# A change to a kernel

A Trainium2 kernel in raw Bass. Each change is traced through the code before it is run; then its result is given, and at the end why.

## The inputs

From the reference program:

~~~python
D_MODEL = 1024
BATCH = 1
SEQ = 1024
DEPTH = 1
CHUNK = 64
Q_BLOCK = 128
SGU_CHUNK = 128
HEAD_DIM = 64
D_ATTN = D_MODEL // 2
N_ATTN_HEADS = D_ATTN // HEAD_DIM
D_SGU = D_MODEL // 2
SGU_GROUP_DIM = 64
N_SGU_GROUPS = D_SGU // SGU_GROUP_DIM
D_MIX = D_ATTN + D_SGU
D_IN = 3 * D_ATTN + N_ATTN_HEADS + 2 * D_SGU
D_FF = -(-8 * D_MODEL // (3 * 256)) * 256
EPS = 1e-6
D_MIX_2 = D_MODEL
SC_WIDTH = D_MIX_2 // 4
SC_GROUPS = 4
SC_KERNEL = 3
GDN_WIDTH = D_MIX_2 // 2
GDN_HEADS = 4
GDN_HEAD_DIM = GDN_WIDTH // GDN_HEADS
GDN_CONV = 4
GDN_CHUNK = 64
SB_WIDTH = D_MIX_2 - SC_WIDTH - GDN_WIDTH
SB_HEADS = 4
SB_HEAD_DIM = SB_WIDTH // SB_HEADS
SB_BLOCK = 128
D_FF_2 = 256 * ((8 * D_MODEL // 3 + 255) // 256)
FFN_CONV = 3
NORM_EPS = 1e-6
SPLIT_SIZES = (SC_WIDTH, SC_WIDTH, SC_WIDTH,
               GDN_WIDTH, GDN_WIDTH, GDN_WIDTH, GDN_WIDTH, GDN_HEADS, GDN_HEADS,
               SB_WIDTH, SB_WIDTH, SB_WIDTH)
_drawn_inputs = setup_inputs
def setup_inputs(seed=0):
    out = dict(first_inputs(seed))
    for name, value in second_inputs(seed + 1).items():
        if name != "x":
            out[name + "_2"] = value
    return out
def setup_inputs(seed=0):
    import zlib
    import numpy as np
    out = dict(_drawn_inputs(seed))
    spreads = {}
    factors = {'sgu_ln_g': 3.972,
     'sgu_ln_b': 8.0,
     'w_gdn_norm_2': 8.0,
     'w_norm_ffn_2': 4.312,
     'w_norm_final_2': 2.784}
    for name, (base, spread) in spreads.items():
        noise = np.random.default_rng([zlib.crc32(name.encode()), seed]).standard_normal(out[name].shape)
        drawn = base * np.exp(spread * noise) if base else spread * noise
        out[name] = __import__('jax').numpy.asarray(drawn.astype(out[name].dtype))
    for name, factor in factors.items():
        out[name] = (out[name] * factor).astype(out[name].dtype)
    return out
~~~

## The kernel

This version passes the check below. Parts that the changes do not touch are left out, as marked.

~~~python
from contextlib import ExitStack
import concourse.bass as bass
from concourse import mybir
ALU = mybir.AluOpType
ACT = mybir.ActivationFunctionType
AX = mybir.AxisListType.X
F32 = mybir.dt.float32
F32R = mybir.dt.float32r
P = 128
S = 1024
D = 1024
NT = S // P
KD = D // P
HALF = 512
# ... lines 15 to 19 left out
RING = 4
FF = 2816
FI = FF // 256
HA = 8
# ... lines 24 to 27 left out
def setup(nc, ctx, a):
    m = Machine()
    m.nc, m.ctx, m.a = nc, ctx, a
    m.at = lambda name, shape, off, dt=F32: nc.alloc_sbuf_tensor_at(name, shape, dt, offset=BASE + int(off * KB))
    m.psum = [ctx.enter_context(nc.psum_tensor(f"bank{b}", [P, HALF], F32)) for b in range(NB)]
    m.xt_hi = m.at("xt_hi", [P, KD, S], 32, F32R)
    m.xt_lo = m.at("xt_lo", [P, KD, S], 64, F32R)
    m.w_raw = m.at("w_raw", [P, RING, HALF], 96)
    m.w_hi = m.at("w_hi", [P, RING, HALF], 104, F32R)
    m.w_lo = m.at("w_lo", [P, RING, HALF], 112, F32R)
    m.ident = m.at("ident", [P, P], 200)
# ... lines 39 to 42 left out
    m.eps = m.at("eps", [P, 1], 206.0625)
    m.loaded = [ctx.enter_context(nc.semaphore(f"slice_loaded{u}")) for u in range(RING)]
    m.hi_done = ctx.enter_context(nc.semaphore("slice_hi_done"))
    m.split = ctx.enter_context(nc.semaphore("slice_split"))
    m.used = ctx.enter_context(nc.semaphore("slice_used"))
    m.slices = 0
    m.norms = m.turns = 0
# ... lines 50 to 56 stand in the diff
    m.norm_hi = m.sem("norm_hi")
    m.norm_lo = m.sem("norm_lo")
    m.dve_step = m.sem("dve_step")
    m.act_step = m.sem("act_step")
    m.dve_steps = m.act_steps = 0
    return m
ROW = {"mix_norm_g": 0, "out_norm_g": 8, "ffn_norm_g": 16, "w_norm_mix_2": 24, "w_norm_ffn_2": 32,
       "b_s": 40, "w_sconv_2": 48, "w_gdn_conv_2": 54, "w_gdn_norm_2": 102}
# ... lines 65 to 103 stand in the diff
        if name == "dve":
            m.dve_steps += 1
            n = m.dve_steps
        else:
            m.act_steps += 1
            n = m.act_steps
        ins.then_inc(sem, 1)
        eng.wait_ge(sem, n)
    return step
def chunk_products(m, pe, base, chunk, token_major, wait_bank=None):
    for k in range(KD):
        u = k % RING
        pe.wait_ge(m.split, base + k + 1)
        for b in range(NB):
            if k == 0 and wait_bank is not None:
                wait_bank(b)
            if token_major:
                col, tok = slice(0, HALF), slice(b * P, (b + 1) * P)
                pairs = [(m.xt_hi, m.w_hi), (m.xt_hi, m.w_lo), (m.xt_lo, m.w_hi)]
                pairs = [(x[:, k, tok], w[:, u, col]) for x, w in pairs]
            else:
                h, n = b // 4, b % 4
                col, tok = slice(n * P, (n + 1) * P), slice(h * HALF, (h + 1) * HALF)
                pairs = [(m.w_hi, m.xt_hi), (m.w_hi, m.xt_lo), (m.w_lo, m.xt_hi)]
                pairs = [(w[:, u, col], x[:, k, tok]) for w, x in pairs]
            for i, (lhs, rhs) in enumerate(pairs):
                mm = pe.matmul(m.psum[b][:, :], lhs, rhs, start=k == 0 and i == 0, stop=k == KD - 1 and i == 2)
            if b == NB - 1:
                mm.then_inc(m.used, 1)
            elif k == KD - 1:
                mm.then_inc(m.bank_done, 1)
def wait_chunk_bank(m, eng, base, chunk, b):
    if b == NB - 1:
# ... lines 137 to 170 stand in the diff
                act.activation(m.xt_hi[:, k, h * HALF:(h + 1) * HALF], m.psum[i % NB][:, :], ACT.Identity,
# ... lines 172 to 180 stand in the diff
                ins.then_inc(m.norm_scaled, 1)
            for i in range(2 * KD):
                h, k = i // KD, i % KD
                dve.wait_ge(m.norm_hi, 16 * turns + i + 1)
                tok = slice(h * HALF, (h + 1) * HALF)
                dve.scalar_tensor_tensor(m.xt_lo[:, k, tok], m.psum[i % NB][:, :],
                                         m.cols[:, gcol + k:gcol + k + 1], m.xt_hi[:, k, tok].bitcast(F32),
                                         ALU.mult, ALU.subtract).then_inc(m.norm_lo, 1)
        @block.tensor
        def _(pe):
            for i in range(2 * KD):
                h, k = i // KD, i % KD
                if k == 0:
                    pe.wait_ge(m.norm_scaled, NT * turns + 4 * (h + 1))
                if i >= NB:
                    pe.wait_ge(m.norm_lo, 16 * turns + i + 1 - NB)
                for j in range(4):
                    mm = pe.transpose(m.psum[i % NB][:, j * P:(j + 1) * P],
                                      dst(4 * h + j, k * P, (k + 1) * P), m.ident[:, :])
                mm.then_inc(m.norm_turned, 1)
    m.norms += 1
    m.turns += 1
def start_stage(m, x_sb, w_s_raw, w_sT):
    nc, a = m.nc, m.a
    rows = m.at("vector_rows", [P, 3, P], 176)
    in_x, in_rows = m.sem("in_x"), m.sem("in_rows")
    made, masked, turned, cols_done = m.sem("made"), m.sem("masked"), m.sem("vec_turned"), m.sem("cols_done")
    in_ws = m.sem("in_ws")
# ... lines 209 to 214 stand in the diff
                v = a[name]
                flat = v.rearrange("a b -> (a b)") if len(v.shape) == 2 else v.rearrange("a b c -> (a b c)")
                n = flat.shape[0] // P
                sp.dma_start(rows[ROW[name]:ROW[name] + n, 0, :],
                             flat.rearrange("(r p) -> r p", p=P)).then_inc(in_rows, 16)
            f = a["w_ffn_conv_2"].rearrange("a b c -> (a b c)").rearrange("(r p) -> r p", p=P)
# ... lines 221 to 228 stand in the diff
            pool.memset(m.ident[:, :], 0.0).then_inc(made, 1)
            pool.memset(m.causal[:, :], 0.0).then_inc(made, 1)
            pool.memset(m.sel[:, :, :], 0.0).then_inc(made, 1)
            pool.memset(m.zero[:, :], 0.0).then_inc(made, 1)
            pool.memset(m.eps[:, :], EPS).then_inc(made, 1)
# ... lines 234 to 236 left out
            pool.affine_select(out=m.ident[:, :], in_=m.ident[:, :], compare_op=ALU.not_equal, fill=1.0,
# ... lines 238 to 244 left out
        def _(pe):
            pe.wait_ge(masked, 3)
            pe.wait_ge(in_rows, 16 * 11)
            for j in range(3):
                mm = pe.transpose(m.psum[0][:, j * P:(j + 1) * P], rows[:, j, :], m.ident[:, :])
            mm.then_inc(turned, 1)
            pe.wait_ge(in_ws, 16)
            for g in range(8):
                mm = pe.transpose(m.psum[1 + g // 4][:, (g % 4) * P:(g % 4 + 1) * P], w_s_raw[:, g, :], m.ident[:, :])
            mm.then_inc(turned, 1)
        @block.vector
        def _(dve):
            dve.wait_ge(turned, 1)
            dve.wait_ge(made, 7)
            dve.tensor_copy(m.cols[:, 0:ROWS1], m.psum[0][:, 0:ROWS1]).then_inc(cols_done, 1)
            dve.tensor_copy(m.cols[:, COL_FFC:COL_FFC + 88], m.psum[0][:, P:P + 88]).then_inc(cols_done, 1)
            dve.tensor_copy(m.cols[:, COL_FFC + 88:COL_FFC + 132], m.psum[0][:, 2 * P:2 * P + 44]).then_inc(cols_done, 1)
            dve.wait_ge(turned, 2)
            for c in range(2):
                dve.tensor_copy(w_sT[:, 4 * c:4 * c + 4, :],
                                m.psum[1 + c][:, :].rearrange("p (g i) -> p g i", g=4)).then_inc(cols_done, 1)
            dve.wait_ge(cols_done, 5)
            dve.memset(w_sT[64:P, :, 0:64], 0.0).then_inc(cols_done, 1)
            dve.wait_ge(cols_done, 6)
def proj1_stage(m, zu, zv, v, q, k_, sp_f, csum):
    nc, a = m.nc, m.a
    base, c0 = m.slices, m.chunks
# ... lines 272 to 277 left out
    in_small, evac, f_split, f_done = m.sem("in_small"), m.sem("p1_evac"), m.sem("f_split"), m.sem("f_done")
    sp_done, lnr, stat_done, f_evac = m.sem("softplus_done"), m.sem("ln_rstd_done"), m.sem("ln_stat"), m.sem("f_evac")
    cols = [1544, 1544 + 512, 1024, 0, 512]
    with nc.Block() as block:
        @block.sync
        def _(sp):
            sp.dma_start(wf[:, :, :], w[:, 1536:1544].rearrange("(k p) n -> p k n", p=P)).then_inc(in_small, 16)
            sp.dma_start(bf[:, :], a["b_f"].rearrange("a h -> h a")).then_inc(in_small, 16)
            sp.dma_start(lng[:, :], a["sgu_ln_g"].to_broadcast([P, 512])).then_inc(in_small, 16)
            sp.dma_start(lnb[:, :], a["sgu_ln_b"].to_broadcast([P, 512])).then_inc(in_small, 16)
            for c, col in enumerate(cols):
                load_slices(m, sp, base, 8 * c, 8, lambda j, u: (
                    m.w_raw[:, u, :], w[bass.ds((j * RING + u) * P, P), col:col + HALF]))
            sp.wait_ge(in_small, 64)
        @block.gpsimd
        def _(pool):
            pool.wait_ge(in_small, 64)
# ... lines 295 to 301 stand in the diff
            for h in range(2):
                tok = slice(h * HALF, (h + 1) * HALF)
# ... lines 304 to 308 left out
            for c in range(5):
# ... lines 310 to 314 left out
                chunk_products(m, pe, base + 8 * c, c0 + c, c < 3, wait_bank)
        @block.scalar
        def _(act):
            act.wait_ge(in_small, 64)
            for h in range(2):
                act.wait_ge(f_done, h + 1)
                act.activation(sp_f[:, 0, h * HALF:(h + 1) * HALF], m.psum[h][0:8, :], ACT.Identity,
                               bias=bf[:, 0:1]).then_inc(f_evac, 1)
# ... lines 323 to 327 left out
            for c in range(3):
                for b in range(NB):
                    wait_chunk_bank(m, act, base + 8 * c, c0 + c, b)
                    if c == 2:
                        ins = act.activation(v[:, b, :], m.psum[b][:, :], ACT.Copy)
                    else:
                        ins = act.activation((zu, zv)[c][:, b, :], m.psum[b][:, :], ACT.Gelu)
# ... lines 335 to 339 left out
        def _(dve):
# ... lines 341 to 352 left out
            for t in range(NT):
# ... lines 354 to 356 left out
                step(dve.tensor_tensor(zv[:, t, :], zv[:, t, :], lnb[:, :], ALU.add))
            for c in range(2):
                for b in range(NB):
                    wait_chunk_bank(m, dve, base + 8 * (3 + c), c0 + 3 + c, b)
                    h, n = b // 4, b % 4
                    dve.tensor_scalar((q, k_)[c][:, n, h * HALF:(h + 1) * HALF], m.psum[b][:, :],
                                      (DH ** -0.5, 1.0)[c], None, ALU.mult).then_inc(evac, 1)
    m.slices += 40
    m.chunks += 5
# ... lines 366 to 376 stand in the diff
    pta, ptd, pv, outd = m.sem("probs_t_act"), m.sem("probs_t_dve"), m.sem("pv"), m.sem("attn_out")
    cbp, cbs, mxs, nms = m.sem("c_bcast"), m.sem("c_rows_done"), m.sem("max_done"), m.sem("neg_max_done")
    def bank1(u):
        return sum(1 for x in units[:u + 1] if x[1] >= 4)
    with nc.Block() as block:
        @block.tensor
        def _(pe):
            for g in range(8):
                pe.matmul(m.psum[g][:, :], w_sT[:, g, :], zv[:, :, g * 64:(g + 1) * 64],
# ... lines 386 to 392 stand in the diff
                        pe.wait_ge(sgu_out, 8)
                    for c in range(2):
# ... lines 395 to 406 left out
            def turn(u):
                h, i = units[u]
                pe.wait_ge(expd, u + 1)
                if u:
                    pe.wait_ge(pta, u)
                    if bank1(u - 1):
# ... lines 413 to 419 stand in the diff
                pe.wait_ge(pta, u + 1)
                if i >= 4:
# ... lines 422 to 424 left out
                for j in range(i + 1):
                    mm = pe.matmul(m.psum[6][:, 64 * (u % 2):64 * (u % 2) + 64], pt[:, u % 2, j, :],
# ... lines 427 to 435 stand in the diff
            values(NU - 1)
        @block.vector
        def _(dve):
            for g in range(8):
                dve.wait_ge(sgu, g + 1)
                dve.scalar_tensor_tensor(gated[:, :, g * 64:(g + 1) * 64],
                                         m.psum[g][:, :].rearrange("p (c d) -> p c d", c=NT),
                                         m.cols[:, ROW["b_s"] + g:ROW["b_s"] + g + 1],
# ... lines 444 to 450 stand in the diff
                    dve.wait_ge(cbs, 2 * h + 2)
                    dve.tensor_tensor(cbd[:, :, :], cb[:, :].rearrange("p (t n) -> p t n", n=P),
                                      m.causal[:, :].unsqueeze(1).to_broadcast([P, NT, P]), ALU.add).then_inc(m.dve_step, 1)
                    m.dve_steps += 1
# ... lines 455 to 465 stand in the diff
                dve.wait_ge(mxs, nmx[0])
                parts = [(c, min(i * P, c + HALF)) for c in range(0, i * P, HALF)]
# ... lines 468 to 474 stand in the diff
                    dve.wait_ge(mxs, nmx[0])
                dve.tensor_scalar(nm[:, u:u + 1], mx[:, u:u + 1], -1.0, None, ALU.mult).then_inc(scored, 1)
            def second_bank(u):
                h, i = units[u]
                if i >= 4:
                    dve.wait_ge(turned, u + 1)
# ... lines 481 to 484 left out
            def out(u):
                h, i = units[u]
# ... lines 487 to 489 left out
                dve.tensor_scalar(attn[:, i, h * DH:(h + 1) * DH], m.psum[6][:, 64 * (u % 2):64 * (u % 2) + 64],
                                  rl[:, u:u + 1], None, ALU.mult).then_inc(outd, 1)
            step = in_turn(m, dve, "dve")
# ... lines 493 to 501 stand in the diff
            out(NU - 1)
        @block.scalar
        def _(act):
            def turned_probs(u):
                h, i = units[u]
                act.wait_ge(turned, u + 1)
# ... lines 508 to 510 left out
                act.activation(pt[:, u % 2, 0:n, :], m.psum[4][:, 0:n * P].rearrange("p (j n) -> p j n", n=P),
                               ACT.Copy).then_inc(pta, 1)
# ... lines 513 to 519 stand in the diff
            turned_probs(NU - 1)
def out_proj_stage(m, w, x_sb, load_x=None):
    nc = m.nc
    base, c0 = m.slices, m.chunks
    n = m.chunks
    evac = m.sem(f"out_evac{n}")
    in_x = m.sem(f"out_x{n}") if load_x is not None else None
    with nc.Block() as block:
        @block.sync
        def _(sp):
            for c in range(2):
                load_slices(m, sp, base, 8 * c, 8, lambda j, u: (
                    m.w_raw[:, u, :], w[bass.ds((j * RING + u) * P, P), c * HALF:(c + 1) * HALF]))
                if c == 0 and load_x is not None:
                    for t in range(NT):
# ... lines 535 to 541 stand in the diff
                chunk_products(m, pe, base + 8 * c, c0 + c, True,
                               (lambda b: pe.wait_ge(evac, 8 * (c - 1) + b + 1)) if c else None)
        @block.vector
        def _(dve):
            if load_x is not None:
                dve.wait_ge(in_x, 16 * NT)
            for c in range(2):
                for b in range(NB):
                    wait_chunk_bank(m, dve, base + 8 * c, c0 + c, b)
                    xs = x_sb[:, b, c * HALF:(c + 1) * HALF]
# ... lines 552 to 557 stand in the diff
    PAD = 2
    raw = m.at("hidden_raw" + tag, [P, 4, PAD + S], 152)
    hid_hi = m.at("hidden_hi" + tag, [P, 2, S], 169, F32R)
    hid_lo = m.at("hidden_lo" + tag, [P, 2, S], 177, F32R)
    mix = m.at("hidden" + tag, [P, 4, S], 0)
    up_v = w_up.rearrange("k (s n) -> k s n", s=2)
    ev_a, ev_d, dn_done, dn_ev = (m.sem(n + tag) for n in ("gate_read", "up_read", "down_done", "down_read"))
    hid, hid_a, acted, sig, tap = (m.sem(n + tag) for n in ("hidden_done", "hidden_hi_done", "hidden_prod", "silu_done", "tap_done"))
    GU, DN = 8, 4
# ... lines 567 to 574 stand in the diff
                                 up_v[k * P:(k + 1) * P, :, bass.ds(i * 256, 256)]).then_inc(m.loaded[u], 16)
            def down_slices(first, i):
                for u in range(DN):
# ... lines 578 to 591 stand in the diff
                for k in range(KD):
                    u = k % RING
                    pe.wait_ge(m.split, first + k + 1)
                    for b in range(NB):
                        if k == 0 and wait_bank is not None:
                            wait_bank(b)
                        h, j, s = b // 4, (b // 2) % 2, b % 2
                        col, tok = slice((2 * s + j) * P, (2 * s + j + 1) * P), slice(h * HALF, (h + 1) * HALF)
# ... lines 600 to 603 left out
                        if b == NB - 1:
                            mm.then_inc(m.used, 1)
                        elif k == KD - 1:
                            mm.then_inc(m.bank_done, 1)
            def down(first, i, last):
                for nh in range(2):
                    for t in range(NT):
                        if nh == 0:
                            if t == 0:
                                pe.wait_ge(m.split, first + 2)
# ... lines 614 to 645 left out
        def _(act):
# ... lines 647 to 652 left out
            def finish(i):
                if conv:
                    act.wait_ge(ev_a, 4 * i + 4)
                    act.wait_ge(ev_d, 4 * i + 4)
                    for c in range(4):
                        act.activation(mix[:, c, :], raw[:, c, PAD:PAD + S], ACT.Identity,
                                       scale=weights_of(i, c, 2)).then_inc(tap, 1)
# ... lines 660 to 734 left out
HG = 4
def proj2_stage(m, sc, qkv, gz, sqk, sv, ab):
    nc, a = m.nc, m.a
    base, c0 = m.slices, m.chunks
# ... lines 739 to 758 left out
    with nc.Block() as block:
        @block.sync
        def _(sp):
            sp.dma_start(wf[:, :, :], w[:, 2816:2824].rearrange("(k p) n -> p k n", p=P)).then_inc(in_small, 16)
            for c in range(NC):
                if len(pieces[c]) == 1:
                    col = pieces[c][0][0]
                    load_slices(m, sp, base, 8 * c, 8, lambda j, u: (
                        m.w_raw[:, u, :], w[bass.ds((j * RING + u) * P, P), col:col + HALF]))
                else:
                    for k in range(KD):
                        u = k % RING
                        sp.wait_ge(m.split, base + 8 * c + k + 1 - RING)
                        (c1, n1), (c2, n2) = pieces[c]
                        sp.dma_start(m.w_raw[:, u, 0:n1], w[k * P:(k + 1) * P, c1:c1 + n1]).then_inc(two[u], 16)
                        sp.dma_start(m.w_raw[:, u, n1:HALF], w[k * P:(k + 1) * P, c2:c2 + n2]).then_inc(m.loaded[u], 16)
            sp.wait_ge(in_small, 16)
        @block.gpsimd
        def _(pool):
            pool.wait_ge(in_small, 16)
            pool.tensor_tensor(wf_hi[:, :, :], wf[:, :, :], m.zero[:, 0:1].unsqueeze(2).to_broadcast([P, KD, 8]),
# ... lines 780 to 786 stand in the diff
                    split_slices(m, pool, base + 32 + k - RING + 1, RING)
            split_slices(m, pool, base + 40, 16)
        @block.tensor
        def _(pe):
# ... lines 791 to 798 left out
            for c in range(NC):
# ... lines 800 to 804 left out
                chunk_products(m, pe, base + 8 * c, c0 + c, c == 5, wait_bank)
        def source(job):
            kind, i = job
            return sc[:, 2 + i, :] if kind == "s" else qkv[:, i, :]
        def tap(job, n):
            kind, i = job
            col = ROW["w_sconv_2"] + 2 * (2 - n) + i if kind == "s" else ROW["w_gdn_conv_2"] + 12 * (3 - n) + i
            return m.cols[:, col:col + 1]
        @block.scalar
        def _(act):
# ... lines 815 to 822 left out
            for c in range(NC):
                for b in range(NB):
                    wait_chunk_bank(m, act, base + 8 * c, c0 + c, b)
                    h, n = b // 4, b % 4
                    if c == 5:
                        dst = gz[:, b, :]
                    else:
                        dst = place(c, n)[:, h * HALF:(h + 1) * HALF]
                    if c == 6 and b == 0:
                        act.wait_ge(sdone, 2)
                    act.activation(dst, m.psum[b][:, :], ACT.Copy,
                                   scale=SBD ** -0.5 if c == 6 and n < 2 else 1.0).then_inc(evac, 1)
# ... lines 835 to 851 left out
        def _(dve):
# ... lines 853 to 857 left out
            for x, job in enumerate(order):
                dve.wait_ge(last_tap, x + 1)
                taps = 2 if job[0] == "s" else 3
                for n in range(1, taps + 1):
                    y = conv[:, x % 2, n:S]
                    ins = dve.scalar_tensor_tensor(y, source(job)[:, 0:S - n], tap(job, n), y, ALU.mult, ALU.add)
# ... lines 864 to 872 left out
SBD = 64
# ... lines 874 to 877 left out
    at = m.at
# ... lines 879 to 891 left out
    made, rows_in, rows, turned = m.sem("delta_masks"), m.sem("delta_in"), m.sem("delta_rows"), m.sem("delta_cols")
# ... lines 893 to 916 left out
        def _(sp):
            sp.wait_ge(made, 1)
            sp.dma_start(col8[0:4, 0:1], a["gdn_dt_bias_2"].rearrange("a h -> h a")).then_inc(rows_in, 16)
            sp.dma_start(col8[0:4, 1:2], a["gdn_a_log_2"].rearrange("a h -> h a")).then_inc(rows_in, 16)
            sp.wait_ge(rows_in, 32)
# ... lines 922 to 1162 left out
    ss, rs = m.at("delta_ss", [P, NT * HG], 100), m.at("delta_rs", [P, NT * HG], 100.25)
# ... lines 1164 to 1222 left out
def stick_stage(m, sqk, sv, y):
# ... lines 1224 to 1226 left out
    zc, sp, acc, A = (m.at(n, [P, 4, HALF], 76 + 8 * i) for i, n in enumerate(("z_capped", "softplus", "later", "weights")))
    made, pe_s, dve_s, act_s, dma = m.sem("sb_made"), m.sem("sb_pe"), m.sem("sb_dve"), m.sem("sb_act"), m.sem("sb_t")
    rounds = [(g, b) for g in range(2) for b in range(4 * g + 3, -1, -1)]
    DN = 16
    evo, extra, values_in = m.sem("sb_out"), m.sem("sb_later"), m.sem("sb_values")
    def cols(g, b):
        return max(0, b - 4 * g) * P
    with nc.Block() as block:
        @block.gpsimd
        def _(pool):
            pool.memset(tri[:, :], -1.0).then_inc(made, 1)
            pool.memset(allm[:, :], -1.0).then_inc(made, 1)
            pool.memset(keep[:, :], 1.0).then_inc(made, 1)
            pool.memset(mneg[:, :], 0.0).then_inc(made, 1)
            pool.wait_ge(made, 4)
            pool.affine_select(out=tri[:, :], in_=tri[:, :], compare_op=ALU.is_ge, fill=0.0, base=0,
                               pattern=[[-1, P]], channel_multiplier=1).then_inc(made, 1)
            pool.affine_select(out=keep[:, :], in_=keep[:, :], compare_op=ALU.is_gt, fill=0.0, base=0,
                               pattern=[[1, P]], channel_multiplier=-1).then_inc(made, 1)
            pool.affine_select(out=mneg[:, :], in_=mneg[:, :], compare_op=ALU.is_gt, fill=NEG, base=0,
                               pattern=[[1, P]], channel_multiplier=-1).then_inc(made, 1)
            pool.wait_ge(made, 7)
# ... lines 1249 to 1286 left out
        def _(dve):
            for n in range(2):
                dve.wait_ge(dma, n + 1)
                for c in range(2):
                    ins = dve.tensor_copy(svt[:, 4 * c:4 * c + 4, 2 * n:2 * n + 2, :],
# ... lines 1292 to 1294 left out
            for r, (g, b) in enumerate(rounds):
                c0 = cols(g, b)
                first = b == 4 * g + 3
# ... lines 1298 to 1311 left out
                for h in range(4):
# ... lines 1313 to 1316 left out
                    elif b >= 4 * g:
# ... lines 1318 to 1320 left out
                        dve.tensor_copy(acc[:, h, c0:c0 + P], sp[:, h, c0:c0 + P]).then_inc(dve_s, 1)
                    else:
                        dve.tensor_tensor(acc[:, h, :], acc[:, h, :], sp[:, h, :], ALU.add).then_inc(dve_s, 1)
# ... lines 1324 to 1330 left out
        def _(act):
            for r, (g, b) in enumerate(rounds):
                c0 = cols(g, b)
                for h in range(4):
                    act.wait_ge(dve_s, DN * r + h + 1)
                    act.activation(zc[:, h, c0:HALF], zc[:, h, c0:HALF], ACT.Exp).then_inc(act_s, 1)
                for h in range(4):
# ... lines 1338 to 1340 left out
                    act.activation(sp[:, h, c0:HALF], zc[:, h, c0:HALF], ACT.Ln, bias=1.0).then_inc(act_s, 1)
                for h in range(4):
                    act.wait_ge(pe_s, 12 * r + 4 + h + 1)
# ... lines 1344 to 1355 stand in the diff
                h, k = i // 4, i % 4
                for j in range(4):
                    mm = pe.transpose(m.psum[i][:, j * P:(j + 1) * P], gz[:, 4 * h + j, k * P:(k + 1) * P], m.ident[:, :])
                mm.then_inc(turned, 1)
        @block.scalar
        def _(act):
            for k, src in direct:
                act.activation(m.xt_hi[:, k, :], src, ACT.Copy).then_inc(hi, 1)
            for i in range(8):
                h, k = i // 4, i % 4
                act.wait_ge(turned, i + 1)
                act.activation(m.xt_hi[:, 2 + k, h * HALF:(h + 1) * HALF], m.psum[i][:, :], ACT.Identity,
                               scale=m.cols[:, gn:gn + 1]).then_inc(hi, 1)
        @block.vector
        def _(dve):
            for n, (k, src) in enumerate(direct):
                dve.wait_ge(hi, n + 1)
                dve.tensor_tensor(m.xt_lo[:, k, :], src, m.xt_hi[:, k, :].bitcast(F32), ALU.subtract).then_inc(lo, 1)
            for i in range(8):
                h, k = i // 4, i % 4
                tok = slice(h * HALF, (h + 1) * HALF)
                dve.wait_ge(hi, 4 + i + 1)
                dve.scalar_tensor_tensor(m.xt_lo[:, 2 + k, tok], m.psum[i][:, :], m.cols[:, gn:gn + 1],
                                         m.xt_hi[:, 2 + k, tok].bitcast(F32), ALU.mult, ALU.subtract).then_inc(lo, 1)
def whole_norm_stage(m, x_sb, gain, out):
# ... lines 1381 to 1387 stand in the diff
        def _(sp):
            sp.dma_start(g[:, :], gain.rearrange("(a n) -> a n", a=1).to_broadcast([P, D])).then_inc(in_g, 16)
            for t in range(NT):
                sp.wait_ge(done, t + 1)
                sp.dma_start(out[t * P:(t + 1) * P, :], x_sb[:, t, :]).then_inc(stored, 16)
# ... lines 1393 to 1404 stand in the diff
def by_tile(ap):
    return ap.rearrange("(t p) n -> p t n", p=P)
def whole(tile):
    return lambda t, c0, c1: tile[:, t, c0:c1]
def program(m, out):
    a = m.a
    x_sb = m.at("x_sb", [P, NT, D], 120)
    spare = m.at("spare", [P, NT, D], 0)
    w_s_raw = m.at("w_s_raw", [P, 8, P], 184)
# ... lines 1414 to 1420 stand in the diff
    sp_f, csum = m.at("sp_f", [8, 3, S], 20), m.at("csum", [8, S], 4)
    proj1_stage(m, zu, zv, v, q, k_, sp_f, csum)
# ... lines 1423 to 1435 stand in the diff
    sqk, sv = m.at("sqk", [P, 4, S], 8), m.at("sv", [P, 2, S], 24)
    ab = m.at("ab", [8, S], 192)
    proj2_stage(m, sc, qkv, gz, sqk, sv, ab)
    t_at = {"a_t": m.at("a_t", [P, HG, NT, P], 32), "kd": m.at("kd", [P, HG, NT, P], 48),
            "elast": m.at("elast", [P, HG, NT], 118.75)}
    heads = [qkv[:, 4 * i:4 * i + 4, :] for i in range(3)]
    delta_stage(m, *heads, ab, t_at)
# ... lines 1443 to 1451 stand in the diff
    with ExitStack() as ctx:
        program(setup(nc, ctx, arrays), out.rearrange("a t n -> (a t) n"))
_INS = ["x", "mix_norm_g", "w_in", "b_f", "sgu_ln_g", "sgu_ln_b", "w_s", "b_s", "out_norm_g", "w_out", "ffn_norm_g",
        "w_gate_up", "w_down", "final_norm_g", "w_norm_mix_2", "w_mix_in_2", "w_sconv_2", "w_gdn_conv_2",
        "gdn_a_log_2", "gdn_dt_bias_2", "w_gdn_norm_2", "w_mix_out_2", "w_norm_ffn_2", "w_ffn_up_2",
# ... lines 1457 to 1472 left out
~~~

## The check

Each version is built for the chip and then run in the instruction-level simulator with its race detector on. The run must end, and the outputs must be finite and agree with the reference within bounds. A version can fail by a data race, a semaphore race, a deadlock, NaN or inf, wrong values, a read of memory that it has not written, or a refusal by the build. The simulator fills memory that was never written with NaN and refuses most reads of bytes that still belong to an earlier tile.

## Change 1, to the kernel above

~~~diff
--- before.py
+++ after.py
@@ -50,7 +50,8 @@
     m.sem = lambda name: ctx.enter_context(nc.semaphore(name))
     m.bank_done = m.sem("bank_done")
     m.chunks = 0
-    m.norm_square = m.sem("norm_square")
+    m.norm_square_a, m.norm_square_d = m.sem("norm_square_act"), m.sem("norm_square_dve")
+    m.squares = {"act": 0, "dve": 0}
     m.norm_rstd = m.sem("norm_rstd")
     m.norm_scaled = m.sem("norm_scaled")
     m.norm_turned = m.sem("norm_turned")
@@ -65,39 +66,36 @@
 ROWS1 = 103
 COL_FFC = ROWS1
 def load_slices(m, sp, base, first, count, source):
-    def one(j, u, fresh):
-        if not fresh:
+    with sp.Fori(1 if first == 0 else 0, count // RING) as j:
+        for u in range(RING):
             sp.wait_ge(m.split, base + first + RING * j + u + 1 - RING)
-        dst, src = source(j, u)
+            dst, src = source(j, u)
+            sp.dma_start(dst, src).then_inc(m.loaded[u], 16)
+def load_first(m, sp, base, source):
+    for u in range(RING):
+        if base:
+            sp.wait_ge(m.split, base + u + 1 - RING)
+        dst, src = source(u)
         sp.dma_start(dst, src).then_inc(m.loaded[u], 16)
-    start = 0
-    if base + first == 0:
+def split_slices(m, pool, base, count, start=0):
+    r0 = base // RING
+    with pool.Fori(start // RING, count // RING) as j:
         for u in range(RING):
-            one(0, u, True)
-        start = 1
-    with sp.Fori(start, count // RING) as j:
-        for u in range(RING):
-            one(j, u, False)
-def split_slices(m, pool, base, count):
-    r0 = base // RING
+            split_slice(m, pool, base + RING * j + u, r0 + j, u, False)
+def split_slice(m, pool, n, r, u, fresh):
     zeros = m.zero[:, 0:1].to_broadcast([P, HALF])
-    def one(j, u, fresh):
-        if not fresh:
-            pool.wait_ge(m.used, base + RING * j + u + 1 - RING)
-        pool.wait_ge(m.loaded[u], 16 * (r0 + j) + 16)
-        pool.tensor_tensor(m.w_hi[:, u, :], m.w_raw[:, u, :], zeros, ALU.add).then_inc(m.hi_done, 1)
-        pool.wait_ge(m.hi_done, base + RING * j + u + 1)
-        pool.tensor_tensor(m.w_lo[:, u, :], m.w_raw[:, u, :], m.w_hi[:, u, :].bitcast(F32),
-                           ALU.subtract).then_inc(m.split, 1)
-    start = 0
-    if base == 0:
-        for u in range(RING):
-            one(0, u, True)
-        start = 1
-    if count // RING > start:
-        with pool.Fori(start, count // RING) as j:
-            for u in range(RING):
-                one(j, u, False)
+    if not fresh:
+        pool.wait_ge(m.used, n + 1 - RING)
+    pool.wait_ge(m.loaded[u], 16 * r + 16)
+    pool.tensor_tensor(m.w_hi[:, u, :], m.w_raw[:, u, :], zeros, ALU.add).then_inc(m.hi_done, 1)
+    pool.wait_ge(m.hi_done, n + 1)
+    pool.tensor_tensor(m.w_lo[:, u, :], m.w_raw[:, u, :], m.w_hi[:, u, :].bitcast(F32),
+                       ALU.subtract).then_inc(m.split, 1)
+def split_first(m, pool, base):
+    for u in range(RING):
+        split_slice(m, pool, base + u, base // RING, u, base == 0)
+def columns_of(m, w, col):
+    return lambda u: (m.w_raw[:, u, :], w[u * P:(u + 1) * P, col:col + HALF])
 def in_turn(m, eng, name):
     sem = m.dve_step if name == "dve" else m.act_step
     def step(ins):
@@ -137,34 +135,50 @@
         eng.wait_ge(m.used, base + KD)
     else:
         eng.wait_ge(m.bank_done, (NB - 1) * chunk + b + 1)
-def norm_square_sums(m, act, src, halves, ss, junk, rstd):
-    n = halves * NT
+def square_sums(m, eng, name, src, halves, ss, junk, tiles):
     width = D // halves
-    for i in range(n):
-        t, g = i % NT, i // NT
-        if m.norms or i:
-            act.wait_ge(m.norm_square, m.norm_squares + i)
-        act.activation(junk[:, 0:width], src(t, g * width, (g + 1) * width), ACT.Square,
-                       accum_out=ss[:, i:i + 1]).then_inc(m.norm_square, 1)
-    m.norm_squares += n
-    act.wait_ge(m.norm_square, m.norm_squares)
+    for t in tiles:
+        for g in range(halves):
+            x, out, acc = src(t, g * width, (g + 1) * width), junk[:, g * width:(g + 1) * width], ss[:, g * NT + t:g * NT + t + 1]
+            sem = m.norm_square_a if name == "act" else m.norm_square_d
+            n = m.squares[name]
+            if n:
+                eng.wait_ge(sem, n)
+            if name == "act":
+                ins = eng.activation(out, x, ACT.Square, accum_out=acc)
+            else:
+                ins = eng.tensor_tensor_reduce(out, x, x, 1.0, 0.0, ALU.mult, ALU.add, acc)
+            ins.then_inc(sem, 1)
+            m.squares[name] += 1
+def inverse_rms(m, act, halves, ss, rstd, half, squares_d):
+    act.wait_ge(m.norm_square_a, m.squares["act"])
+    act.wait_ge(m.norm_square_d, squares_d)
     step = in_turn(m, act, "act")
-    step(act.activation(rstd[:, 0:n], ss[:, 0:n], ACT.Ln, scale=1.0 / width, bias=m.eps[:, 0:1]))
-    act.activation(rstd[:, 0:n], rstd[:, 0:n], ACT.Exp, scale=-0.5).then_inc(m.norm_rstd, 1)
-def norm_stage(m, src, dst, halves, gcol, scratch, extra=None):
+    pick = lambda t: t[:, 0:halves * NT].rearrange("p (g t) -> p g t", t=NT)[:, :, 4 * half:4 * half + 4]
+    step(act.activation(pick(rstd), pick(ss), ACT.Ln, scale=halves / D, bias=m.eps[:, 0:1]))
+    act.activation(pick(rstd), pick(rstd), ACT.Exp, scale=-0.5).then_inc(m.norm_rstd, 1)
+def norm_tiles(half, name):
+    return (4 * half, 4 * half + 1) if name == "act" else (4 * half + 2, 4 * half + 3)
+def norm_stage(m, src, dst, halves, gcol, scratch, first=None):
     nc = m.nc
     r, turns = m.norms, m.turns
-    ss = m.at(f"ss{r}", [P, 16], scratch + 4)
-    rstd = m.at(f"rstd{r}", [P, 16], scratch + 4.0625)
-    junk = m.at(f"junk{r}", [P, D], scratch)
-    if r == 0:
-        m.norm_squares = 0
+    ss = m.at(f"ss{r}", [P, 16], scratch + 8)
+    rstd = m.at(f"rstd{r}", [P, 16], scratch + 8.0625)
+    junk_a, junk_d = m.at(f"junk_a{r}", [P, D], scratch), m.at(f"junk_d{r}", [P, D], scratch + 4)
+    sq_d = m.squares["dve"]
     with nc.Block() as block:
-        if extra is not None:
-            extra(block)
+        if first is not None:
+            @block.sync
+            def _(sp):
+                load_first(m, sp, m.slices, first)
+            @block.gpsimd
+            def _(pool):
+                split_first(m, pool, m.slices)
         @block.scalar
         def _(act):
-            norm_square_sums(m, act, src, halves, ss, junk, rstd)
+            for half in range(2):
+                square_sums(m, act, "act", src, halves, ss, junk_a, norm_tiles(half, "act"))
+                inverse_rms(m, act, halves, ss, rstd, half, sq_d + 2 * halves * (half + 1))
             for i in range(2 * KD):
                 h, k = i // KD, i % KD
                 act.wait_ge(m.norm_turned, 16 * turns + i + 1)
@@ -172,9 +186,12 @@
                                scale=m.cols[:, gcol + k:gcol + k + 1]).then_inc(m.norm_hi, 1)
         @block.vector
         def _(dve):
-            dve.wait_ge(m.norm_rstd, r + 1)
+            for half in range(2):
+                square_sums(m, dve, "dve", src, halves, ss, junk_d, norm_tiles(half, "dve"))
             width = D // halves
             for t in range(NT):
+                if t % 4 == 0:
+                    dve.wait_ge(m.norm_rstd, 2 * r + t // 4 + 1)
                 for g in range(halves):
                     ins = dve.tensor_scalar(dst(t, g * width, (g + 1) * width), src(t, g * width, (g + 1) * width),
                                             rstd[:, g * NT + t:g * NT + t + 1], None, ALU.mult)
@@ -209,6 +226,8 @@
     with nc.Block() as block:
         @block.sync
         def _(sp):
+            for t in range(NT):
+                sp.dma_start(x_sb[:, t, :], a["x"][0, t * P:(t + 1) * P, :]).then_inc(in_x, 16)
             sp.wait_ge(made, 7)
             for name in ("mix_norm_g", "out_norm_g", "ffn_norm_g", "w_norm_mix_2", "w_norm_ffn_2", "b_s",
                          "w_sconv_2", "w_gdn_conv_2", "w_gdn_norm_2"):
@@ -221,8 +240,6 @@
             sp.dma_start(rows[0:88, 1, :], f[0:88, :]).then_inc(in_rows, 16)
             sp.dma_start(rows[0:44, 2, :], f[88:132, :]).then_inc(in_rows, 16)
             sp.dma_start(w_s_raw[:, :, :], a["w_s"].rearrange("a g i j -> i (a g) j")).then_inc(in_ws, 16)
-            for t in range(NT):
-                sp.dma_start(x_sb[:, t, :], a["x"][0, t * P:(t + 1) * P, :]).then_inc(in_x, 16)
             sp.wait_ge(in_x, 16 * NT)
         @block.gpsimd
         def _(pool):
@@ -295,7 +312,7 @@
             pool.tensor_tensor(wf_hi[:, :, :], wf[:, :, :], m.zero[:, 0:1].unsqueeze(2).to_broadcast([P, KD, 8]), ALU.add).then_inc(f_split, 1)
             pool.wait_ge(f_split, 1)
             pool.tensor_tensor(wf_lo[:, :, :], wf[:, :, :], wf_hi[:, :, :].bitcast(F32), ALU.subtract).then_inc(f_split, 1)
-            split_slices(m, pool, base, 40)
+            split_slices(m, pool, base, 40, RING)
         @block.tensor
         def _(pe):
             pe.wait_ge(f_split, 2)
@@ -366,11 +383,11 @@
 def mix1_stage(m, attn, gated, zu, zv, v, q, k_, csum, w_sT):
     nc = m.nc
     cb, cbd = m.at("c_rows", [P, S], 32), m.at("c_rows_masked", [P, NT, P], 36)
-    sc = m.at("scores", [P, 2, S], 40)
+    sc = m.at("scores", [P, 3, S], 64)
     pt = m.at("probs_t", [P, 2, NT, P], 48)
     nm, ls, rl, m0 = (m.at(n, [P, 64], 56 + i / 4) for i, n in enumerate(("neg_max", "sums", "inv_sums", "max0")))
     mx = m.at("row_max", [P, 64], 57)
-    units = [(h, i) for h in range(HA) for i in range(NT)]
+    units = [(h, i) for h in range(HA) for i in (7, 0, 6, 1, 5, 2, 4, 3)]
     NU = len(units)
     sgu, sgu_out = m.sem("sgu"), m.sem("sgu_out")
     qk, scored, expd, turned = m.sem("qk"), m.sem("scored"), m.sem("probs"), m.sem("probs_turned")
@@ -386,7 +403,7 @@
                           start=True, stop=True).then_inc(sgu, 1)
             def scores(u):
                 h, i = units[u]
-                if i == 0:
+                if u % NT == 0:
                     if u:
                         pe.wait_ge(cbs, 2 * h)
                     else:
@@ -413,7 +430,7 @@
                         pe.wait_ge(ptd, bank1(u - 1))
                 for j in range(i + 1):
                     mm = pe.transpose(m.psum[4 + j // 4][:, (j % 4) * P:(j % 4 + 1) * P],
-                                      sc[:, u % 2, j * P:(j + 1) * P], m.ident[:, :])
+                                      sc[:, u % 3, j * P:(j + 1) * P], m.ident[:, :])
                 mm.then_inc(turned, 1)
             def values(u):
                 h, i = units[u]
@@ -427,9 +444,10 @@
                                    v[:, j, h * DH:(h + 1) * DH], start=j == 0, stop=j == i)
                 mm.then_inc(pv, 1)
             scores(0)
+            scores(1)
             for u in range(NU):
-                if u + 1 < NU:
-                    scores(u + 1)
+                if u + 2 < NU:
+                    scores(u + 2)
                 turn(u)
                 if u:
                     values(u - 1)
@@ -444,7 +462,7 @@
                                          zu[:, :, g * 64:(g + 1) * 64], ALU.add, ALU.mult).then_inc(sgu_out, 1)
             def score(u):
                 h, i = units[u]
-                if i == 0:
+                if u % NT == 0:
                     for c in range(2):
                         dve.wait_ge(cbp, 2 * h + c + 1)
                         dve.tensor_copy(cb[:, c * HALF:(c + 1) * HALF], m.psum[7][:, :]).then_inc(cbs, 1)
@@ -455,11 +473,11 @@
                     dve.wait_ge(m.dve_step, m.dve_steps)
                 s = u % 2
                 dve.wait_ge(qk, u + 1)
-                if u >= 2:
-                    dve.wait_ge(turned, u - 1)
+                if u >= 3:
+                    dve.wait_ge(turned, u - 2)
                 c0, d0 = i // 4, (i % 4) * P
                 first = m0 if i else mx
-                ins = dve.tensor_tensor_reduce(sc[:, s, i * P:(i + 1) * P], m.psum[2 * s + c0][:, d0:d0 + P],
+                ins = dve.tensor_tensor_reduce(sc[:, u % 3, i * P:(i + 1) * P], m.psum[2 * s + c0][:, d0:d0 + P],
                                                cbd[:, i, :], 1.0, NEG * 10, ALU.add, ALU.max, first[:, u:u + 1])
                 ins.then_inc(mxs, 1)
                 nmx[0] += 1
@@ -468,7 +486,7 @@
                 for n, (c, e) in enumerate(parts):
                     src = m0 if n == 0 else mx2
                     dst = mx if n == len(parts) - 1 else mx2
-                    ins = dve.tensor_tensor_reduce(sc[:, s, c:e], m.psum[2 * s + c // HALF][:, 0:e - c],
+                    ins = dve.tensor_tensor_reduce(sc[:, u % 3, c:e], m.psum[2 * s + c // HALF][:, 0:e - c],
                                                    cb[:, c:e], 1.0, src[:, u:u + 1], ALU.add, ALU.max, dst[:, u:u + 1])
                     ins.then_inc(mxs, 1)
                     nmx[0] += 1
@@ -493,9 +511,10 @@
             nmx = [0]
             mx2 = m.at("max1", [P, 64], 57.25)
             score(0)
+            score(1)
             for u in range(NU):
-                if u + 1 < NU:
-                    score(u + 1)
+                if u + 2 < NU:
+                    score(u + 2)
                 second_bank(u)
                 if u:
                     out(u - 1)
@@ -513,7 +532,7 @@
             for u in range(NU):
                 h, i = units[u]
                 act.wait_ge(scored, u + 1)
-                act.activation(sc[:, u % 2, 0:(i + 1) * P], sc[:, u % 2, 0:(i + 1) * P], ACT.Exp,
+                act.activation(sc[:, u % 3, 0:(i + 1) * P], sc[:, u % 3, 0:(i + 1) * P], ACT.Exp,
                                bias=nm[:, u:u + 1], accum_out=ls[:, u:u + 1]).then_inc(expd, 1)
                 if u:
                     turned_probs(u - 1)
@@ -535,7 +554,7 @@
                         sp.dma_start(x_sb[:, t, :], load_x[t * P:(t + 1) * P, :]).then_inc(in_x, 16)
         @block.gpsimd
         def _(pool):
-            split_slices(m, pool, base, 16)
+            split_slices(m, pool, base, 16, RING)
         @block.tensor
         def _(pe):
             for c in range(2):
@@ -552,6 +571,9 @@
                     dve.tensor_tensor(xs, m.psum[b][:, :], xs, ALU.add).then_inc(evac, 1)
     m.slices += 16
     m.chunks += 2
+def up_first(m, w_up):
+    v = w_up.rearrange("k (s n) -> k s n", s=2)
+    return lambda u: (m.w_raw[:, u, :].rearrange("p (s n) -> p s n", s=2), v[u * P:(u + 1) * P, :, 0:256])
 def ffn_stage(m, w_up, w_down, x_sb, conv):
     nc = m.nc
     base, c0, tag = m.slices, m.chunks, "_conv" if conv else ""
@@ -567,8 +589,8 @@
     with nc.Block() as block:
         @block.sync
         def _(sp):
-            def up_slices(first, i):
-                for k in range(GU):
+            def up_slices(first, i, start=0):
+                for k in range(start, GU):
                     u, n = k % RING, first + k
                     sp.wait_ge(m.split, n + 1 - RING)
                     sp.dma_start(m.w_raw[:, u, :].rearrange("p (s n) -> p s n", s=2),
@@ -578,14 +600,14 @@
                     sp.wait_ge(m.split, first + u + 1 - RING)
                     sp.dma_start(m.w_raw[:, u, :], w_down[bass.ds(i * 256 + (u % 2) * P, P),
                                                           (u // 2) * HALF:(u // 2 + 1) * HALF]).then_inc(m.loaded[u], 16)
-            up_slices(base, 0)
+            up_slices(base, 0, RING)
             with sp.Fori(0, FI - 1) as i:
                 up_slices(base + GU + 12 * i, i + 1)
                 down_slices(base + 2 * GU + 12 * i, i)
             down_slices(base + GU + 12 * (FI - 1), FI - 1)
         @block.gpsimd
         def _(pool):
-            split_slices(m, pool, base, 12 * FI)
+            split_slices(m, pool, base, 12 * FI, RING)
         @block.tensor
         def _(pe):
             def up(first, wait_bank):
@@ -780,7 +802,7 @@
                                ALU.add).then_inc(f_split, 1)
             pool.wait_ge(f_split, 1)
             pool.tensor_tensor(wf_lo[:, :, :], wf[:, :, :], wf_hi[:, :, :].bitcast(F32), ALU.subtract).then_inc(f_split, 1)
-            split_slices(m, pool, base, 32)
+            split_slices(m, pool, base, 32, RING)
             for k in range(KD):
                 pool.wait_ge(two[k % RING], 16 * (k // RING + 1))
                 if k % RING == RING - 1:
@@ -1344,12 +1366,18 @@
                     if r:
                         act.wait_ge(pe_s, 12 * (r - 1) + 8 + h + 1)
                     act.activation(A[:, h, c0:HALF], m.psum[h][:, c0:HALF], ACT.Exp).then_inc(act_s, 1)
-def gather_stage(m, sc, gz, y_sb):
+def gather_stage(m, sc, gz, y_sb, first):
     nc = m.nc
     hi, lo, turned = m.sem("gather_hi"), m.sem("gather_lo"), m.sem("gather_turned")
     gn = ROW["w_gdn_norm_2"]
     direct = [(0, sc[:, 0, :]), (1, sc[:, 1, :]), (6, y_sb[:, 0, :]), (7, y_sb[:, 1, :])]
     with nc.Block() as block:
+        @block.sync
+        def _(sp):
+            load_first(m, sp, m.slices, first)
+        @block.gpsimd
+        def _(pool):
+            split_first(m, pool, m.slices)
         @block.tensor
         def _(pe):
             for i in range(8):
@@ -1381,7 +1409,9 @@
     nc = m.nc
     r = m.norms
     ss, rstd = m.at(f"ss_whole{r}", [P, 16], 60), m.at(f"rstd_whole{r}", [P, 16], 60.125)
-    junk, g = m.at(f"junk_whole{r}", [P, D], 52), m.at(f"gain_whole{r}", [P, D], 56)
+    junk_a, junk_d = m.at(f"junk_whole_a{r}", [P, D], 48), m.at(f"junk_whole_d{r}", [P, D], 52)
+    g = m.at(f"gain_whole{r}", [P, D], 56)
+    sq_d = m.squares["dve"]
     in_g, done, stored = (m.sem(f"{n}{r}") for n in ("in_gain", "normed", "stored"))
     with nc.Block() as block:
         @block.sync
@@ -1393,12 +1423,17 @@
             sp.wait_ge(stored, 16 * NT)
         @block.scalar
         def _(act):
-            norm_square_sums(m, act, whole(x_sb), 1, ss, junk, rstd)
+            for half in range(2):
+                square_sums(m, act, "act", whole(x_sb), 1, ss, junk_a, norm_tiles(half, "act"))
+                inverse_rms(m, act, 1, ss, rstd, half, sq_d + 2 * (half + 1))
         @block.vector
         def _(dve):
-            dve.wait_ge(m.norm_rstd, r + 1)
+            for half in range(2):
+                square_sums(m, dve, "dve", whole(x_sb), 1, ss, junk_d, norm_tiles(half, "dve"))
             dve.wait_ge(in_g, 16)
             for t in range(NT):
+                if t % 4 == 0:
+                    dve.wait_ge(m.norm_rstd, 2 * r + t // 4 + 1)
                 dve.scalar_tensor_tensor(x_sb[:, t, :], x_sb[:, t, :], rstd[:, t:t + 1], g[:, :],
                                          ALU.mult, ALU.mult).then_inc(done, 1)
     m.norms += 1
@@ -1414,7 +1449,8 @@
     w_sT = m.at("w_sT", [P, 8, P], 16)
     start_stage(m, x_sb, w_s_raw, w_sT)
     spare1 = m.at("x_scaled", [P, NT, D], 152)
-    norm_stage(m, whole(x_sb), whole(spare1), 1, ROW["mix_norm_g"], 8)
+    norm_stage(m, whole(x_sb), whole(spare1), 1, ROW["mix_norm_g"], 6,
+               columns_of(m, a["w_in"][0], 1544))
     zu, zv = m.at("zu", [P, NT, 512], 120), m.at("zv", [P, NT, 512], 136)
     v = m.at("v", [P, NT, 512], 152)
     q, k_ = m.at("q", [P, 4, S], 168), m.at("k", [P, 4, S], 184)
@@ -1423,13 +1459,14 @@
     mix1_stage(m, zv, zu, zu, zv, v, q, k_, csum, w_sT)
     def merged(t, c0, c1):
         return zv[:, t, c0:c1] if c1 <= 512 else zu[:, t, c0 - 512:c1 - 512]
-    norm_stage(m, merged, merged, 2, ROW["out_norm_g"], 8)
+    norm_stage(m, merged, merged, 2, ROW["out_norm_g"], 6, columns_of(m, a["w_out"][0], 0))
     out_proj_stage(m, a["w_out"][0], x_sb, a["x"][0])
-    norm_stage(m, whole(x_sb), whole(spare), 1, ROW["ffn_norm_g"], 152)
+    norm_stage(m, whole(x_sb), whole(spare), 1, ROW["ffn_norm_g"], 152, up_first(m, a["w_gate_up"][0]))
     ffn_stage(m, a["w_gate_up"][0], a["w_down"][0], x_sb, False)
     x_dram = m.nc.dram_tensor("x_between", [S, D], F32, kind="Internal").ap()
     whole_norm_stage(m, x_sb, a["final_norm_g"], x_dram)
-    norm_stage(m, whole(x_sb), whole(spare), 1, ROW["w_norm_mix_2"], 152)
+    norm_stage(m, whole(x_sb), whole(spare), 1, ROW["w_norm_mix_2"], 152,
+               columns_of(m, a["w_mix_in_2"][0], 0))
     sc = m.at("sc", [P, 6, S], 0)
     qkv = m.at("qkv", [P, 12, S], 120)
     gz = m.at("gz", [P, NT, 512], 168)
@@ -1443,9 +1480,9 @@
     scan_stage(m, *heads, t_at, gz)
     y_sb = m.at("y_sb", [P, 2, S], 184)
     stick_stage(m, sqk, sv, y_sb)
-    gather_stage(m, sc, gz, y_sb)
+    gather_stage(m, sc, gz, y_sb, columns_of(m, a["w_mix_out_2"][0], 0))
     out_proj_stage(m, a["w_mix_out_2"][0], x_sb, x_dram)
-    norm_stage(m, whole(x_sb), whole(spare), 1, ROW["w_norm_ffn_2"], 152)
+    norm_stage(m, whole(x_sb), whole(spare), 1, ROW["w_norm_ffn_2"], 152, up_first(m, a["w_ffn_up_2"][0]))
     ffn_stage(m, a["w_ffn_up_2"][0], a["w_ffn_down_2"][0], x_sb, True)
     whole_norm_stage(m, x_sb, a["w_norm_final_2"], out)
 def build(nc, out, **arrays):
~~~

### Trace

1. Hunks, in the diff's order.
- setup: `norm_square` becomes `norm_square_a` and `norm_square_d`, with host counts `m.squares`.
- `load_slices` starts its Fori at 1 when `first == 0`. New `load_first`, `split_slice`, `split_first` and `columns_of`. `split_slices` takes `start`.
- `square_sums` and `inverse_rms` replace `norm_square_sums`. Tiles are shared between ScalarE and VectorE, and `norm_rstd` rises twice per norm.
- `norm_stage`: two junk buffers, `ss` at scratch+8, and sync and gpsimd bodies that prefetch four slices.
- start: the x loads move to the front.
- proj1, out_proj, ffn, proj2: the first four slices are dropped.
- mix1: `sc` gets three slots at 64 KB, units are reordered, look-ahead is 2.
- gather: prefetch. whole_norm: the split sums. program: scratch 6 and the `first` arguments.

2. Are slice counts conserved? In proj1 base = 0. `load_first` issues u = 0..3 without waits, and `split_first` uses `fresh = base == 0`, so `loaded[u] >= 16` and `hi_done`/`split` reach 4. proj1 then runs Fori(1, 2) for c = 0. At j=1, u=0 it waits split >= 0+0+4+0+1-4 = 1, which is slice 0 of the slot. Chunk 1 has first = 8 and starts at j = 0, waiting split >= 5. Pool's Fori(1, 10) covers n = 4..39, with loaded >= 32 at r = 1. Total 40, and `m.slices += 40` agrees.

3. out_proj: base 40. The prefetch waits split >= 37..40 and used >= 37..40, all met by proj1's end; loaded >= 16*10+16 = 176. Fori(1, 4) then gives n = 44..55. ffn: `up_slices(base, 0, RING)` loads k = 4..7, and pool Fori(1, 33) completes 132. proj2: 32 with start 4, then the two-piece chunk unchanged through `split_slices(..., RING)` with start 0. Counts close.

4. Does each prefetch fetch the right columns? proj1's `cols[0]` is 1544, matching `columns_of(..., 1544)`. out_proj's c = 0 is column 0. `up_first` takes `0:256` of each half, which is `bass.ds(i * 256, 256)` at i = 0, in the same `p s n` view. proj2's `pieces` is left out, so column 0 as its first chunk is not visible; the split widths (768 + 1536 columns before the gate) and the two-piece chunk at 32 fit it.

5. Do the prefetch bytes collide? The ring holds 96..120 KB. Norm stages touch xt 32..96, x_sb or zu/zv at 120..152, spare 0..32 or 152..184, and scratch. None meets the ring. In gather, stick's `later` and `weights` end at 108 KB, but they belong to the earlier block; gather itself reads sc at 0, gz at 168 and y_sb at 184. `m.zero` is written in start_stage. Pool's RAW from w_hi to w_lo is held by `pool.wait_ge(m.hi_done, n + 1)`. That wait matters because the Trainium skill's GPSIMD page says consecutive Pool instructions are no barrier between the cores.

6. Scratch. Scratch 6: junk_a 6..10, junk_d 10..14, ss 14..14.0625, rstd to 14.125. `w_sT` starts at 16 and must survive the first norm; it does. `csum` at 4..8 is written after the first norm and is dead by the second. Scratch 152: 152..160.125, above x_sb's end at 152. whole_norm: 48..56 junk, gain 56..60, ss 60; xt is idle there.

7. Sums. For halves = 1 ACT does tiles 0, 1 then 4, 5; DVE does 2, 3, 6, 7. `inverse_rms` waits `norm_square_d` at sq_d+2, then sq_d+4; for halves = 2, +4 and +8. `sq_d` is taken before the block, so the DVE body's own counting cannot disturb it. Each engine waits for its previous square before rewriting junk. `ss` column g*8+t is filled for all eight t, so Ln reads no unwritten column. Ln to Exp is held by `step`.

8. Could in-place scaling overwrite tiles still being squared? `merged` and whole_norm write their source. DVE finishes its own squares first in order, then waits norm_rstd >= 2r+1 before tiles 0..3; ACT increments that after squares 0, 1 and the DVE count for 2, 3. Tiles 4..7 wait 2r+2, after ACT's 4, 5 and DVE's 6, 7. ACT's half-1 Ln writes columns 4..7 and 12..15 while DVE reads 0..3 and 8..11: disjoint elements. Every norm, whole ones included, adds exactly 2, and r counts both kinds.

9. New operands: `tensor_tensor_reduce(out, x, x, 1.0, 0.0, mult, add, acc)` has the argument order of mix1's call. Both inputs are the same SBUF tensor, so they start in one quadrant. `pick` is a [P, g, 4] view; `scale=halves / D` equals 1/width.

10. mix1 slots: `sc` 12 KB at 64..76, over xt_lo, which proj1 finished. Score u writes slot u%3 after turned >= u-2, meaning unit u-3 was transposed: u = 3 needs 1, u = 63 needs 61. exp and transpose both use u%3.

11. Does look-ahead 2 deadlock? PE trip u: scores(u+2), turn(u), values(u-1). DVE trip u: score(u+2) needs qk u+3 (PE, same trip) and turned >= u (PE trip u-1); second_bank(u) needs turn(u); out(u-1) needs values(u-1). ACT trip u: exp(u), then turned_probs(u-1), which feeds turn(u). No cycle. Head change at u = 8: PE trip 6 waits cbs >= 2, met by score(0). DVE reaches score(8) after out(4), fed by PE trip 5.

12. Score banks 2*(u%2): scores(u+2) must not start before score(u) has read. The wait is in left-out lines. A wait in terms of its own u was already needed, because the old loop also reused the pair every two units; moving the call earlier does not weaken it, and a scored wait of u-1 or u is reachable.

13. Unit order: `u % NT == 0` replaces `i == 0` on both engines, so cb is rebuilt once per head by the first unit, i = 7. `bank1` counts i >= 4 over the list, so it holds in any order. For pt reuse, turn(u) follows values(u-2) on PE, and matmuls complete in program order by the Trainium skill's TensorE page. i = 0 writes `mx` directly with empty `parts`.

14. start_stage: the moved x loads write 120..152, away from rows at 176 and w_s_raw at 184; `sp.wait_ge(in_x, 16 * NT)` still ends the body.

15. No fault found. The riskiest access is score(u+2) writing a third slot while two units are in flight, closed by `dve.wait_ge(turned, u - 2)`; the ring prefetch is closed by the matching `RING` starts. The residue is unseen lines. The forecast is that it passes.

Verdict before the run: it passes the check (chance of passing: 86 in 100).

### Result

The version passed the check.

## Why change 1 passed

A near version read memory that it had not written, or went out of bounds:

~~~text
RuntimeError: Attempt to read data for sbuf tensor w_sT_63 (id: 20) accessed memory that's potentially conflicting with
  - ss0_155 (line 31, 
~~~

From that version to this one:

~~~diff
--- before.py
+++ after.py
@@ -1450,5 +1450,5 @@
     start_stage(m, x_sb, w_s_raw, w_sT)
     spare1 = m.at("x_scaled", [P, NT, D], 152)
-    norm_stage(m, whole(x_sb), whole(spare1), 1, ROW["mix_norm_g"], 8,
+    norm_stage(m, whole(x_sb), whole(spare1), 1, ROW["mix_norm_g"], 6,
                columns_of(m, a["w_in"][0], 1544))
     zu, zv = m.at("zu", [P, NT, 512], 120), m.at("zv", [P, NT, 512], 136)
@@ -1460,5 +1460,5 @@
     def merged(t, c0, c1):
         return zv[:, t, c0:c1] if c1 <= 512 else zu[:, t, c0 - 512:c1 - 512]
-    norm_stage(m, merged, merged, 2, ROW["out_norm_g"], 8, columns_of(m, a["w_out"][0], 0))
+    norm_stage(m, merged, merged, 2, ROW["out_norm_g"], 6, columns_of(m, a["w_out"][0], 0))
     out_proj_stage(m, a["w_out"][0], x_sb, a["x"][0])
     norm_stage(m, whole(x_sb), whole(spare), 1, ROW["ffn_norm_g"], 152, up_first(m, a["w_gate_up"][0]))
~~~

The place most easily broken is the scratch of the first norm. `norm_stage` used to need one junk buffer, with `ss` at `scratch + 4`. It now holds `junk_a`, then `junk_d` at `scratch + 4`, `ss` at `scratch + 8` and `rstd` at `scratch + 8.0625`.

`start_stage` fills `w_sT`, `[P, 8, P]` at 16, so 16 to 20 KB. It must last until mix1's `pe.matmul(m.psum[g][:, :], w_sT[:, g, :], ...)`. With scratch 6 the buffers lie at 6..10, 10..14, 14..14.0625 and 14.0625..14.125 KB, below 16.

The near version passed 8, which puts `ss0` at 16..16.0625 KB, on the first 64 bytes per partition of `w_sT`. Its message names that pair: a read of `w_sT_63` meets memory of `ss0_155`. The reading instruction is not printed; likely it is the mix1 matmul. The rest of the message is cut off; by the same sum `rstd0` would also have landed there.

The deciding rule comes from the check and its message: most reads of bytes that another tile has taken are refused, this read of `w_sT` among them. The overlap itself comes from the code. In the starting kernel `ss` stood at 8 + 4 = 12 KB, clear of `w_sT`. The second norm also went from 8 to 6, but no run shows that call failing.

The trace in hindsight. The forecast was right. Step 6 decided it: it laid out scratch 6 as 6..10, 10..14, 14..14.0625 and 14.125, and noted "`w_sT` starts at 16 and must survive the first norm". The near run confirms exactly that hazard. Step 15 ranked the third score slot as the riskiest access, while the near failure was the one that step 6 closed. One reason in step 5 does not hold: the GPSIMD page warns of partitions that a different core wrote, while the `w_hi` and `w_lo` instructions both cover all 128 partitions from the same start, so each core reads back its own part and that rule does not make the `hi_done` wait matter. The verdict does not rest on it.

Step 12 rested on a left-out wait before reuse of the score banks, and step 4 on the left-out `pieces`. The pass settles both for the simulator only; the chip was not run.

To carry over. When a scratch region gains a buffer, add up every tile's end from its base offset and compare it with each tile that must outlive the stage, such as `w_sT` here, which is written before the norm and read after it.
